# A change to a kernel

A Trainium2 kernel in raw Bass. Each change is traced through the code before it is run; then its result is given, and at the end why.

## The inputs

From the reference program:

~~~python
D_MODEL = 1024
BATCH = 1
SEQ = 512
DEPTH = 1
N_HEADS = 8
QK_NOPE_DIM = 64
QK_ROPE_DIM = 32
V_HEAD_DIM = 64
Q_LORA_RANK = 256
KV_LORA_RANK = 128
ATTN_WIDTH = N_HEADS * V_HEAD_DIM
CONV_WIDTH = 512
CONV_K = 3
N_BRANCH = 2
BRANCH_WIDTH = 512
D_FF = 2816
N_SUB = 3
ROPE_THETA = 10000.0
Q_BLOCK = 128
EPS = 1e-6
IN_COLS = Q_LORA_RANK + KV_LORA_RANK + QK_ROPE_DIM + 3 * CONV_WIDTH + N_BRANCH * D_MODEL
DEPTH_2 = 2
GRID_W = 64
CTX_LEN = 256
EXPAND = 2
D_INNER = EXPAND * D_MODEL
HG_HEAD_DIM = 128
HG_HEADS = D_INNER // HG_HEAD_DIM
HG_STREAMS = 5
FT_GROUPS = 8
FT_GROUP_DIM = D_INNER // FT_GROUPS
CHUNK = 64
N_MIXERS = 2
N_HGRN = (DEPTH_2 + 1) // 2
N_FOURIER = DEPTH_2 // 2
_drawn_inputs = setup_inputs
def setup_inputs(seed=0):
    out = dict(first_inputs(seed))
    for name, value in second_inputs(seed + 1).items():
        if name != "x":
            out[name + "_2"] = value
    return out
def setup_inputs(seed=0):
    import zlib
    import numpy as np
    out = dict(_drawn_inputs(seed))
    spreads = {}
    factors = {'b_ada': 2.951,
     'q_a_norm': 8.0,
     'kv_a_norm': 8.0,
     'q_norm_nope': 8.0,
     'k_norm_nope': 8.0,
     'q_norm_rope': 8.0,
     'k_norm_rope': 8.0,
     'ctx_2': 8.0,
     'c_ctx_2': 8.0,
     'ada_b_2': 7.52,
     'norm_g_2': 4.502,
     'hg_lb_logits_2': 8.0,
     'hg_norm_g_2': 8.0}
    for name, (base, spread) in spreads.items():
        noise = np.random.default_rng([zlib.crc32(name.encode()), seed]).standard_normal(out[name].shape)
        drawn = base * np.exp(spread * noise) if base else spread * noise
        out[name] = __import__('jax').numpy.asarray(drawn.astype(out[name].dtype))
    for name, factor in factors.items():
        out[name] = (out[name] * factor).astype(out[name].dtype)
    return out
~~~

## The kernel

This version passes the check below. Parts that the changes do not touch are left out, as marked.

~~~python
from contextlib import ExitStack
import numpy as np
import concourse.bass as bass
from concourse import mybir
ALU = mybir.AluOpType
ACT = mybir.ActivationFunctionType
AX = mybir.AxisListType
F32 = mybir.dt.float32
F32R = mybir.dt.float32r
I32 = mybir.dt.int32
U8 = mybir.dt.uint8
P = 128
T, TC = 512, 256
D = 1024
KD = D // P
FF = 2816
KF = FF // P
W2S = 3
# ... lines 19 to 21 left out
HG = 16
# ... lines 23 to 25 left out
ATT_SCALE = float((DN + DR) ** -0.5)
NEG = -3.0e38
RING = 3
LEAD = 2
N_FFN = 2 * KF + KD * W2S
N_IN = 4
N_CONV = 12
N_UP = 3
N_GB = 3 * KD
N_OUT = KD
S_FFN1 = 0
S_MIX = S_FFN1 + N_FFN
S_FFN2 = S_MIX + N_IN + N_CONV + N_UP + N_GB + N_OUT
S_HG = S_FFN2 + N_FFN
S_FT = S_HG + 6 * HG
# ... lines 41 to 43 left out
N_VEC = 17
COLS = {}
# ... lines 46 to 54 left out
def build(nc, ws, ada, colsd, constd, maskd, dftcd, dftsd, xd, ctxd, posd, out):
    with ExitStack() as ctx:
        def sem(name):
            return ctx.enter_context(nc.semaphore(name))
        def sb(name, shape, dt=F32, where=ctx):
            return where.enter_context(nc.sbuf_tensor(name, shape, dt))
        raw = sb("raw", [P, RING, D])
# ... lines 62 to 67 stand in the diff
        acc = sb("acc", [P, T])
        rs = sb("rs", [P, T])
        cols = sb("cols", [P, N_COLS])
        cst = sb("cst", [P, len(CONST), P])
        mod = cols[:, COLS["bias"][0]:COLS["bias"][0] + 8 * N_VEC]
        cact = sb("cact", [P, 24])
        coef = sb("coef", [P, 8])
        gain = sb("gain", [P, 8])
        red = sb("red", [P, 8])
        epsc = sb("epsc", [P, 1])
        nt = sb("nt", [P, 2, T])
        sil, s32 = nt[:, 0, :], nt[:, 1, :]
        with ExitStack() as ph:
            sH = sb("sH", [P, KF, T], F32R, ph)
# ... lines 82 to 87 stand in the diff
            pacc = sb("pacc", [P, 2, D], F32, ph)
        ps = ctx.enter_context(nc.psum_tensor("ps", [P, 8, T], F32))
        def col(name, i=0, n=1):
            return cols[:, COLS[name][0] + i:COLS[name][0] + i + n]
        def const(name):
            return cst[:, CONST[name], :]
        loaded = [sem(f"loaded{i}") for i in range(RING)]
        hi_ready = sem("hi_ready")
        lo_ready = sem("lo_ready")
        slot_done = sem("slot_done")
# ... lines 98 to 110 left out
        ada_r = sem("ada_r")
        sq_done = sem("sq_done")
        acc_step = sem("acc_step")
        ms_done = sem("ms_done")
        rs_step = sem("rs_step")
# ... lines 116 to 118 left out
        nl_done = sem("nl_done")
        sil_done = sem("sil_done")
        ffn_mul = sem("ffn_mul")
        ffn_h = sem("ffn_h")
# ... lines 123 to 128 stand in the diff
        def at(s, g=0, per=0):
            return s + g * per
        def split_hi(act, s, g=0, per=0):
            j, n = s % RING, at(s, g, per)
            act.wait_ge(loaded[j], at(16 * (s // RING + 1), g, 16 * per // RING))
            act.wait_ge(slot_done, n + 1)
            act.activation(wh[:, j, :], raw[:, j, :], ACT.Copy).then_inc(hi_ready, 1)
        def split_lo(dve, s, g=0, per=0):
            j, n = s % RING, at(s, g, per)
            dve.wait_ge(hi_ready, n + 1)
            dve.tensor_tensor(wl[:, j, :], raw[:, j, :], wh[:, j, :].bitcast(F32), ALU.subtract).then_inc(lo_ready, 1)
        def products(pe, o, a_hi, a_lo, b_hi, b_lo, start, stop, **kw):
            pe.matmul(o, a_hi, b_hi, start=start, stop=False, **kw)
            pe.matmul(o, a_hi, b_lo, start=False, stop=False, **kw)
            return pe.matmul(o, a_lo, b_hi, start=False, stop=stop, **kw)
        def slot_ready(pe, s, g=0, per=0):
            pe.wait_ge(lo_ready, at(s, g, per) + RING + 1)
        def wait_slot(eng, s, g=0, per=0):
            eng.wait_ge(slot_done, at(s, g, per) + RING + 1)
# ... lines 148 to 156 left out
        def gemm_pair(pe, banks, s, first, xh=hH, xl=hL):
            slot_ready(pe, s)
            slot_ready(pe, s + 1)
            for k in range(KD):
                w = slice(k * P, (k + 1) * P)
                pe.wait_ge(nh_done, first + k + 1)
                for u in range(2):
                    j, o = (s + u) % RING, ps[:, banks[u], :]
                    pe.matmul(o, wh[:, j, w], xh[:, k, :], start=k == 0, stop=False)
                    pe.matmul(o, wl[:, j, w], xh[:, k, :], start=False, stop=False)
                pe.wait_ge(nl_done, first + k + 1)
                for u in range(2):
                    last = pe.matmul(ps[:, banks[u], :], wh[:, (s + u) % RING, w], xl[:, k, :], start=False, stop=k == KD - 1)
            return last
# ... lines 171 to 174 left out
        def norm_pe(pe, m, bank, n=T):
            pe.wait_ge(acc_step, 8 * m + 8)
            pe.matmul(ps[:, bank, 0:n], const("ones"), acc[:, 0:n], start=True, stop=False)
            pe.wait_ge(sq_done, 8 * m + 8)
            pe.matmul(ps[:, bank, 0:n], const("ones"), sq[:, 0:n], start=False, stop=True).then_inc(ms_done, 1)
        def inv_rms_act(act, m, bank, n=T):
            act.wait_ge(ms_done, m + 1)
            act.activation(rs[:, 0:n], ps[:, bank, 0:n], ACT.Ln, bias=epsc[:, :], scale=1.0 / D).then_inc(rs_step, 1)
            act.wait_ge(rs_step, 2 * m + 1)
            act.activation(rs[:, 0:n], rs[:, 0:n], ACT.Exp, scale=-0.5).then_inc(rs_step, 1)
        def norm_act(act, m, bank, shift, n=T, dst=hH):
            inv_rms_act(act, m, bank, n)
            for k in range(KD):
                act.wait_ge(nt_done, 8 * m + k + 1)
                act.activation(dst[:, k, 0:n], nt[:, k % 2, 0:n], ACT.Identity, bias=shift[:, k:k + 1]).then_inc(nh_done, 1)
        def norm_gain(dve, m, w, scale):
            if m:
                dve.wait_ge(nt_done, 8 * m)
            dve.scalar_tensor_tensor(gain[:, :], scale, 1.0, w, ALU.add, ALU.mult).then_inc(gain_done, 1)
        def norm_dve(dve, m, shift, n=T, dh=hH, dl=hL, src=xT):
            dve.wait_ge(rs_step, 2 * m + 2)
            dve.wait_ge(gain_done, m + 1)
            def scaled(k):
                if 8 * m + k >= 2:
                    dve.wait_ge(nl_done, 8 * m + k - 1)
                dve.scalar_tensor_tensor(nt[:, k % 2, 0:n], src[:, k, 0:n], gain[:, k:k + 1], rs[:, 0:n],
                                         ALU.mult, ALU.mult).then_inc(nt_done, 1)
            scaled(0)
            for k in range(KD):
                if k + 1 < KD:
                    scaled(k + 1)
                dve.wait_ge(nh_done, 8 * m + k + 1)
                dve.scalar_tensor_tensor(dl[:, k, 0:n], nt[:, k % 2, 0:n], shift[:, k:k + 1],
                                         dh[:, k, 0:n].bitcast(F32), ALU.add, ALU.subtract).then_inc(nl_done, 1)
        def acc_clear(dve, m):
            if m:
                dve.wait_ge(ms_done, m)
            dve.memset(acc[:, :], 0.0).then_inc(acc_step, 1)
        def acc_add(dve, m, k, n=T):
            dve.wait_ge(sq_done, 8 * m + k + 1)
            dve.wait_ge(acc_step, 8 * m + k + 1)
            dve.tensor_tensor(acc[:, 0:n], acc[:, 0:n], sq[:, 0:n], ALU.add).then_inc(acc_step, 1)
        def square(act, m, k, src, n=T):
            act.wait_ge(acc_step, 8 * m + k + 1)
            act.activation(sq[:, 0:n], src, ACT.Square).then_inc(sq_done, 1)
        def resid_dve(dve, r, bank, o, m):
            dve.wait_ge(coef_done, 1)
            xo = xT[:, bass.ds(o, 1), :].rearrange("p a t -> p (a t)") if not isinstance(o, int) else xT[:, o, :]
            co = coef[:, bass.ds(o, 1)] if not isinstance(o, int) else coef[:, o:o + 1]
            dve.scalar_tensor_tensor(xo, ps[:, bank, :], co, xo, ALU.mult, ALU.add).then_inc(resid, 1)
        def pick(t, o):
            return t[:, o, :] if isinstance(o, int) else t[:, bass.ds(o, 1), :].rearrange("p a t -> p (a t)")
        def collect_pe(pe, job):
            pe.wait_ge(ada_step, 8 * job + 8 + ADA_RING)
            pe.wait_ge(ada_r, 3 * job + 6)
            for j in range(KD):
                last = pe.transpose(ps[:, 6 + j // 4, (j % 4) * P:(j % 4 + 1) * P], aacc[:, j * P:(j + 1) * P], const("ident"))
            last.then_inc(ada_t, 1)
        def collect_dve(dve, c, v):
            dve.wait_ge(ada_t, c + 1)
            if not (isinstance(c, int) and c == 0):
                dve.wait_ge(ada_r, 3 * c)
            for b in range(2):
                dve.tensor_reduce(red[:, 4 * b:4 * b + 4], ps[:, 6 + b, :].rearrange("p (j k) -> p j k", k=P),
                                  AX.X, ALU.add).then_inc(ada_r, 1)
            dve.wait_ge(ada_r, 3 * c + 2)
            if isinstance(v, int):
                dst = mod[:, 8 * v:8 * v + 8]
# ... lines 243 to 249 stand in the diff
            for u in range(2):
                gemm(pe, ps[:, 2 * p + u, :], s0 + 2 * p + u, g, 6, hH, hL).then_inc(slot_done, 1)
        def ffn_pe(pe, i, s0, m):
            pe.wait_ge(ffn_mul, KF * i + 1)
# ... lines 254 to 282 stand in the diff
                split_hi(act, s + LEAD, g, 6)
                wait_slot(act, s, g, 6)
                act.wait_ge(ffn_mul, KF * i + q + 3)
                act.activation(sil, ps[:, 2 * (p % 3), :], ACT.Silu).then_inc(sil_done, 1)
                split_hi(act, s + 1 + LEAD, g, 6)
                act.wait_ge(ffn_mul, KF * i + q + 4)
                act.activation(pick(sH, q), s32, ACT.Copy).then_inc(ffn_h, 1)
# ... lines 290 to 292 left out
            pair_last = KF - 1
            split_hi(act, s0 + 42 + LEAD)
            wait_slot(act, s0 + 42)
            act.wait_ge(ffn_mul, KF * i + pair_last + 3)
            act.activation(sil, ps[:, 0, :], ACT.Silu).then_inc(sil_done, 1)
            split_hi(act, s0 + 43 + LEAD)
# ... lines 299 to 312 stand in the diff
                split_lo(dve, s + 1 + LEAD, g, 6)
                if between:
                    between()
                dve.wait_ge(sil_done, KF * i + q + 1)
                wait_slot(dve, s + 1, g, 6)
                dve.wait_ge(ffn_l, KF * i + q + 1)
                dve.tensor_tensor(s32, sil, ps[:, 2 * p + 1, :], ALU.mult).then_inc(ffn_mul, 1)
# ... lines 320 to 358 stand in the diff
                pool.wait_ge(ada_step, 8 * job + k + 1)
                pool.dma_start(araw[:, k % ADA_RING, :], w).then_inc(ada_ld[k % ADA_RING], 16)
        def ada_sum(dve, job, c, lo, hi):
            per = KD // ADA_RING
            for k in range(lo, hi):
                dve.wait_ge(ada_ld[k % ADA_RING], 16 * per * job + 16 * (k // ADA_RING + 1))
                f = cact[:, c + k:c + k + 1]
                if k == 0:
                    dve.wait_ge(ada_t, job + 2)
                    dve.tensor_scalar(aacc[:, :], araw[:, 0, :], f, None, ALU.mult).then_inc(ada_step, 1)
                else:
                    dve.wait_ge(ada_step, 8 * job + k + ADA_RING)
                    dve.scalar_tensor_tensor(aacc[:, :], araw[:, k % ADA_RING, :], f, aacc[:, :],
                                             ALU.mult, ALU.add).then_inc(ada_step, 1)
        RB = (0, 2 * KD)
# ... lines 374 to 462 left out
        def values_pe(pe, h):
# ... lines 464 to 472 left out
            r = slice(64 * (h % 2), 64 * (h % 2) + 64)
            for n, j in enumerate(T_ORDER):
                pe.wait_ge(at_c, 4 * h + n + 1)
                last = pe.matmul(ps[r, 7, j * P:T], vT[:, j, h * DV:(h + 1) * DV], pt[:, h % 2, TOFF[j]:TOFF[j] + T - j * P],
# ... lines 477 to 483 stand in the diff
                gemm(pe, ps[:, i, :], B0 + i, 0, 0, hH, hL).then_inc(slot_done, 1)
            for i in range(4):
# ... lines 486 to 488 left out
                pe.matmul(ps[:, (7, 7, 0, 1)[i], :], const("bd_rope" if i == 3 else "ones"), csq[:, i % 2, :],
# ... lines 490 to 492 left out
            pe.matmul(ps[:, 2, :], const("rot"), c32[:, 3, :], start=True, stop=True).then_inc(kr_rot, 1)
# ... lines 494 to 568 left out
            for o in range(KD):
# ... lines 570 to 576 left out
                last.then_inc(slot_done, 1)
        def conv_gate_act(act, c):
            wait_slot(act, B_CONV[c] + 2)
            act.wait_ge(cv_step, 7 * c + 1)
            act.activation(cy[:, :], ps[:, CB_BANKS[c][2], :], ACT.Copy).then_inc(cv_g, 1)
        def conv_high_act(act, c):
# ... lines 583 to 589 stand in the diff
            act.activation(cosT[:, :], cosT[:, :], ACT.Abs).then_inc(tb_sin, 1)
            act.wait_ge(tb_step, 10)
            act.activation(cosT[:, :], cosT[:, :], ACT.Sin).then_inc(tb_sin, 1)
            for i in range(4):
                if i:
                    split_hi(act, B0 + i + LEAD)
                wait_slot(act, B0 + i)
                act.activation(c32[:, i, :], ps[:, i, :], ACT.Copy).then_inc(c_sq, 1)
                if i >= 2:
                    act.wait_ge(c_ms, i - 1)
                act.activation(csq[:, i % 2, :], ps[:, i, :], ACT.Square).then_inc(c_sq, 1)
# ... lines 601 to 639 left out
            for h in range(HEADS):
                for i in S_ORDER:
# ... lines 642 to 645 left out
                    act.activation(pr[:, h % 2, POFF[i]:POFF[i] + (i + 1) * P], ps[:, b, c0:c0 + (i + 1) * P], ACT.Exp,
                                   bias=st[:, h % 2, 4 + i:5 + i], scale=ATT_SCALE,
# ... lines 648 to 699 left out
        def mix_dve(dve):
# ... lines 701 to 804 left out
            with dve.Fori(0, 4) as g:
                for t in range(2):
# ... lines 807 to 817 left out
                    dve.tensor_tensor(pick(mL, o), cy[:, :], pick(mH, o).bitcast(F32), ALU.subtract).then_inc(gb_l, 1)
            for o in range(KD):
                split_lo(dve, B_OUT + o + LEAD)
                wait_slot(dve, B_OUT + o)
                dve.scalar_tensor_tensor(xT[:, o, :], ps[:, o, :], mod[:, 40 + o:41 + o], xT[:, o, :], ALU.mult, ALU.add).then_inc(resid, 1)
                if o < KD - 1:
                    acc_add(dve, 2, o)
        def mix_pool(pool):
            pool.wait_ge(rs_step, 4)
            pool.dma_start(sinT[:, :].bitcast(I32), posd.partition_broadcast(P)).then_inc(s_pos, 16)
        W = T + TC
# ... lines 829 to 836 stand in the diff
            sg_f = sb("sg_f", [P, 2, W], F32, ph)
            XL = sb("XL", [P, 2, W], F32, ph)
# ... lines 839 to 848 left out
            zs = sb("zs", [P, T], F32, ph)
# ... lines 850 to 865 stand in the diff
        h_sg = sem("h_sg")
# ... lines 867 to 911 left out
        def hg_slots(i):
            if isinstance(i, int):
                if i == 0:
                    return S_HG + 5, 0, {"f0": 0, "f1": 1, "q": 2, "z": 3, "v": 4}
# ... lines 916 to 940 stand in the diff
            j = s % RING
            for k in range(KD):
                w = slice(k * P, (k + 1) * P)
                last = products(pe, ps[:, bank, TC * half:TC * half + TC], wh[:, j, w], wl[:, j, w], hcH[:, k, :], hcL[:, k, :],
                                k == 0, k == KD - 1, skip_group_check=True)
            return last
# ... lines 947 to 982 left out
        def step_pe(pe, i, more, prev):
# ... lines 984 to 1050 left out
            if more:
                pe.wait_ge(h_q, at(2, i, 1))
                con_pe(pe, s + a["v"], 3, 0).then_inc(slot_done, 1)
            pe.wait_ge(h_st, at(8, i, 8))
            for c in range(4):
                r_ = slice(c * P, (c + 1) * P)
                pe.matmul(ps[:, 7, r_], vt6[:, c, :], scT[:, r_], start=(c == 0), stop=False, skip_group_check=True)
            for d in range(2):
                for c in range(4):
                    r_ = slice(c * P, (c + 1) * P)
# ... lines 1061 to 1080 stand in the diff
            con_pe(pe, s + 4, 3, 0).then_inc(slot_done, 1)
            pe.wait_ge(h_clear, 4)
            step_pe(pe, 0, True, False)
            with pe.Fori(1, HG - 1) as i:
# ... lines 1085 to 1137 left out
        def step_act(act, i, more, prev):
# ... lines 1139 to 1170 left out
            for c in range(3):
# ... lines 1172 to 1176 left out
                act.activation(dst, src, ACT.Copy).then_inc(h_kc, 1)
            split("v")
# ... lines 1179 to 1187 stand in the diff
            for d in range(2):
                if d:
                    split_hi(act, s + d + LEAD)
                gates_act(act, s + d, 0, 0, d)
            split_hi(act, s + 2 + LEAD)
# ... lines 1193 to 1203 left out
            act.activation(sq[:, :], ps[:, 7, :], ACT.Square).then_inc(h_os, 1)
            rms_act(act, last)
            split_hi(act, S_HG + 6 * HG - 1 + LEAD)
# ... lines 1207 to 1213 stand in the diff
            after(dve, h_xc, (2 * NL + 2) * n)
            for d in range(2):
                dve.tensor_scalar((XL[:, 0, :], XR[:, 1, :])[d], sg_f[:, d, :], hcol(lbc, 2, d, n), hcol(lbc, 1, d, n), ALU.mult, ALU.add).then_inc(h_in, 1)
                dve.tensor_scalar(fp[:, d, 0:W], sg_f[:, d, :], hcol(lbc, 1, d, n), hcol(lbc, 0, d, n), ALU.mult, ALU.add).then_inc(h_in, 1)
            dve.wait_ge(h_in, at(4, n, 4))
            dve.wait_ge(h_q, n + 1)
            dve.tensor_tensor(kd[:, :], XL[:, 0, 0:T], XR[:, 1, 0:T], ALU.add).then_inc(h_kd, 1)
# ... lines 1221 to 1315 left out
        def hg_dve(dve):
            dve.wait_ge(ada_r, 51)
# ... lines 1318 to 1325 stand in the diff
            dve.tensor_tensor(lbc[:, 0:2, :], lb.rearrange("p (r n) -> p r n", r=2),
                              lbc[:, 2, :].unsqueeze(1).broadcast_to([P, 2, 32]), ALU.subtract).then_inc(lb_step, 1)
            dve.wait_ge(lb_e, 1)
            dve.tensor_tensor(lbc[:, 2, :], lbc[:, 0, :], lbc[:, 1, :], ALU.add).then_inc(lb_step, 1)
# ... lines 1330 to 1334 left out
            dve.tensor_scalar(lbc[:, 1, :], lbc[:, 0, :], -1.0, 1.0, ALU.mult, ALU.add).then_inc(lb_step, 1)
            dve.tensor_scalar(lbc[:, 2, :], lbc[:, 0, :], 1.0, -1.0, ALU.mult, ALU.add).then_inc(lb_step, 1)
# ... lines 1337 to 1355 left out
            split_lo(dve, S_HG + 6 * HG - 1 + LEAD)
            yl_dve(dve, last)
# ... lines 1358 to 1364 stand in the diff
            rig = XR[:, 1:2, T:].rearrange("p d (b t) -> p d b t", t=2 * lv)[:, :, :, lv:2 * lv]
            if l:
                pool.wait_ge(h_xc, at(2 * l, n, 2 * NL + 2))
            pool.tensor_tensor(lef, lef, spread(blocks_of(l, T, TC, 1)[:, 0:1], lv), ALU.mult).then_inc(h_xc, 1)
            pool.tensor_tensor(rig, rig, spread(blocks_of(l, T, TC, 0)[:, 1:2], lv), ALU.mult).then_inc(h_xc, 1)
        def step_pool(pool, n):
            for l in range(NL):
                lv = 1 << l
                if l:
                    pool.wait_ge(h_f, at(l, n, NL))
                    pool.wait_ge(h_xr, at(l, n, NL))
                else:
                    pool.wait_ge(h_in, at(4, n, 4))
                pool.wait_ge(h_mg, at(3 * l + 3, n, 3 * NL))
                right = halves(XR[:, :, 0:T], lv)[1]
                pool.tensor_tensor(right, right, spread(blocks_of(l, 0, T, 0), lv), ALU.mult).then_inc(h_xr, 1)
                context_level(pool, n, l)
            pool.wait_ge(h_f, at(NL, n, NL))
# ... lines 1383 to 1389 stand in the diff
        with ExitStack() as ph:
            tcH = sb("tcH", [P, 2, TC], F32R, ph)
            tcL = sb("tcL", [P, 2, TC], F32R, ph)
            tsH = sb("tsH", [P, 8, TC], F32R, ph)
            tsL = sb("tsL", [P, 8, TC], F32R, ph)
# ... lines 1395 to 1428 left out
        def ft_in_pe(pe, s, i, first=None):
            if first is not None:
                gemm_pair(pe, (0, 1), s, first).then_inc(slot_done, 2)
            for u in range(2 if first is not None else 0, 4):
                gemm(pe, ps[:, u, :], s + u, i, 6, hH, hL).then_inc(slot_done, 1)
# ... lines 1434 to 1452 left out
        def ft_out_pe(pe, s, i, g):
            slot_ready(pe, s + 1, i, 6)
            pe.wait_ge(fy_l, at(2, g, 2))
            pe.wait_ge(fz_done, at(4, g, 2)) if not isinstance(g, int) or g < FG - 1 else None
            for o in range(KD):
                if o >= 4:
                    pe.wait_ge(resid, at(FT_R + o - 3, g, 8))
                w = slice(o * P, (o + 1) * P)
                for c in range(2):
                    j = (s + c) % RING
                    last = products(pe, ps[:, o % 4, :], wh[:, j, w], wl[:, j, w], fyH[:, c, :], fyL[:, c, :], c == 0, c == 1)
# ... lines 1464 to 1472 stand in the diff
            ft_tokens_pe(pe, 0)
            ft_in_pe(pe, S_FT + 4, 0)
            with pe.Fori(1, FG - 1) as i:
                ft_channels_pe(pe, i)
                ft_out_pe(pe, S_FT + 2, i, i - 1)
                ft_tokens_pe(pe, i)
                pe.wait_ge(resid, i * 8 + FT_R)
# ... lines 1480 to 1486 left out
        def ft_in_act(act, s, i, n, between=None):
# ... lines 1488 to 1499 left out
            for u in range(2):
# ... lines 1501 to 1503 left out
                act.wait_ge(fy_m, n * 2) if not isinstance(n, int) or n else None
                act.activation(fz[:, u, :], ps[:, 2 + u, :], ACT.Silu).then_inc(fz_done, 1)
        def ft_channels_act(act, i):
            for t in range(4):
                act.wait_ge(f1, at(t + 1, i, 4))
                if t == 0:
                    act.wait_ge(f2, i * 2) if not isinstance(i, int) or i else None
                act.activation(aH[:, t, :], ps[:, 4 + t, :], ACT.Copy).then_inc(fa_h, 1)
        def ft_tokens_act(act, i):
            for c in range(2):
                act.wait_ge(fy_m, at(c + 1, i, 2))
                if c == 0:
# ... lines 1516 to 1522 stand in the diff
                act.activation(dst, traw[:, FT_AT[n]:FT_AT[n + 1], :], ACT.Copy).then_inc(ft_th, 1)
            ft_in_act(act, S_FT, 0, 0, table)
            ft_channels_act(act, 0)
            ft_tokens_act(act, 0)
            ft_in_act(act, S_FT + 4, 0, 1)
# ... lines 1528 to 1534 left out
            s = S_FT + 2 + 6 * last
            split_hi(act, s + LEAD)
            ft_channels_act(act, last)
            split_hi(act, s + 1 + LEAD)
            ft_tokens_act(act, last)
# ... lines 1540 to 1546 stand in the diff
                if between:
                    between(u)
            wait_slot(dve, s + 1, i, 6)
            dve.wait_ge(fu_c, at(1, n, 1))
            dve.tensor_tensor(sd[:, 0, :], ps[:, 0, :], us[:, :], ALU.add).then_inc(fu_s, 1)
            dve.tensor_tensor(sd[:, 1, :], ps[:, 0, :], us[:, :], ALU.subtract).then_inc(fu_s, 1)
            dve.wait_ge(fu_s, at(2, n, 2))
            dve.wait_ge(fu_h, at(0, n, 1)) if not isinstance(n, int) or n else None
            dve.tensor_tensor(fd[:, :, 0, :], sd[:, :, 0:TC], sd[:, :, TC:T], ALU.add).then_inc(fu_f, 1)
            dve.tensor_tensor(fd[:, :, 1, :], sd[:, :, 0:TC], sd[:, :, TC:T], ALU.subtract).then_inc(fu_f, 1)
# ... lines 1557 to 1566 left out
        def ft_tokens_dve(dve, i):
            for c in range(2):
                dve.wait_ge(f2, at(c + 1, i, 2))
                dve.wait_ge(fz_done, at(c + 1, i, 2))
                if c == 0:
                    dve.wait_ge(fy_l, i * 2) if not isinstance(i, int) or i else None
                dve.tensor_tensor(by_parity(fy[:, c, :]), ps[:, 4 + c, :].rearrange("p (two m) -> p two m", two=2),
                                  by_parity(fz[:, c, :]), ALU.mult).then_inc(fy_m, 1)
            for c in range(2):
                dve.wait_ge(fy_h, at(c + 1, i, 2))
                dve.tensor_tensor(fyL[:, c, :], fy[:, c, :], fyH[:, c, :].bitcast(F32), ALU.subtract).then_inc(fy_l, 1)
        def ft_out_dve(dve, g, total=False):
            for o in range(KD):
                dve.wait_ge(fo, at(o + 1, g, 8))
# ... lines 1581 to 1591 stand in the diff
                dve.tensor_tensor(lo, traw[:, FT_AT[n]:FT_AT[n + 1], :], hi.bitcast(F32), ALU.subtract).then_inc(ft_tl, 1)
            ft_in_dve(dve, S_FT, 0, 0, table)
            ft_channels_dve(dve, 0)
            ft_tokens_dve(dve, 0)
            ft_in_dve(dve, S_FT + 4, 0, 1)
# ... lines 1597 to 1611 left out
        def ft_pool(pool):
            pool.wait_ge(resid, FT_R)
            for n in range(3):
                src = dftcd if n == 0 else dftsd[:, 4 * n - 4:4 * n, :]
                if n:
# ... lines 1617 to 1625 stand in the diff
            for k in range(KD):
                src_ready(pe, k)
                for a in range(4):
                    last = pe.transpose(ps[:, (5, 6)[k % 2], a * P:(a + 1) * P], xT[:, k, a * P:(a + 1) * P], const("ident"))
# ... lines 1630 to 1643 left out
        def _(sp):
# ... lines 1645 to 1659 left out
            for n in range(N_SLOTS // RING * RING, N_SLOTS):
                sp.wait_ge(lo_ready, n + 1)
                sp.dma_start(raw[:, n % RING, :], ws[n]).then_inc(loaded[n % RING], 16)
# ... lines 1663 to 1666 left out
        def _(pool):
            pool.memset(epsc[:, :], EPS).then_inc(setup, 1)
            pool.wait_ge(s_cact, 1)
            pool.wait_ge(rs_step, 2)
# ... lines 1671 to 1683 stand in the diff
        def _(act):
            act.wait_ge(s_small, 32)
            act.activation(cact[:, :], col("c", 0, 24), ACT.Silu).then_inc(s_cact, 1)
            act.preload_act_table_set(EXP_LN)
            act.wait_ge(setup, 1)
            for k in range(KD):
                act.wait_ge(xt_t, k + 1)
                act.activation(xT[:, k, :], ps[:, k % 4, :], ACT.Copy).then_inc(xt_c, 1)
                act.wait_ge(acc_step, k + 1)
                act.activation(sq[:, :], ps[:, k % 4, :], ACT.Square).then_inc(sq_done, 1)
# ... lines 1694 to 1705 left out
        def _(pe):
# ... lines 1707 to 1716 left out
            for v in range(2):
                pe.wait_ge(s_pacc, 8 * v + 8)
                if v:
                    pe.wait_ge(ada_r, 2)
# ... lines 1721 to 1726 left out
            norm_pe(pe, 2, 0)
            spin_pe(pe, 1, S_FFN2)
# ... lines 1729 to 1735 stand in the diff
            dve.sem_inc(lo_ready, RING)
            dve.sem_inc(h_ms, 1)
            dve.sem_inc(ada_step, ADA_RING)
            dve.sem_inc(ffn_mul, 3)
            dve.sem_inc(ffn_l, 1)
            dve.sem_inc(resid, 2)
# ... lines 1742 to 1790 left out
    at = QR + KVR
# ... lines 1792 to 1835 left out
def host_arrays(i):
# ... lines 1837 to 1839 left out
    ada = np.concatenate([a1, a2])
# ... lines 1841 to 1869 left out
    const = {"ident": np.eye(P, dtype=f), "ones": np.ones((P, P), f), "bd_even": blocks([64, 32, 32]),
# ... lines 1871 to 1897 left out
~~~

## The check

Each version is built for the chip and then run in the instruction-level simulator with its race detector on. The run must end, and the outputs must be finite and agree with the reference within bounds. A version can fail by a data race, a semaphore race, a deadlock, NaN or inf, wrong values, a read of memory that it has not written, or a refusal by the build. The simulator fills memory that was never written with NaN and refuses most reads of bytes that still belong to an earlier tile. The race detector takes semaphore waits and drains, with what follows from them, as order. Queue order serves between TensorE's matmuls and transposes, except in the row-tile case below; on another engine it does not order a compute instruction's write after an earlier compute instruction's read, whatever the distance. It also counts as data races, when nothing orders them, two engines on one PSUM bank and 32-partition quadrant, reads included; two matmuls from different row tiles of one tiling mode into one bank and quadrant; and two Pool instructions in which different Q7 cores both read or both write the same 16 partitions, the cores being counted from each operand's start partition. A wait on an engine's compute instruction covers its earlier compute instructions. Most reads of SBUF or PSUM bytes last written under another tensor's name are refused, padding included.

## Change 1, to the kernel above

~~~diff
--- before.py
+++ after.py
@@ -62,6 +62,13 @@
         wh = sb("wh", [P, RING, D], F32R)
         wl = sb("wl", [P, RING, D], F32R)
         xT = sb("xT", [P, KD, T])
+        with ExitStack() as ph:
+            cin = sb("cin", [P, 2, D], F32, ph)
+            cxT = sb("cxT", [P, KD, TC], F32, ph)
+            cxsq = sb("cxsq", [P, 2, TC], F32, ph)
+            cxacc = sb("cxacc", [P, TC], F32, ph)
+            cxrs = sb("cxrs", [P, TC], F32, ph)
+            cxgain = sb("cxgain", [P, 8], F32, ph)
         hH = sb("hH", [P, KD, T], F32R)
         hL = sb("hL", [P, KD, T], F32R)
         sq = sb("sq", [P, T])
@@ -82,6 +89,10 @@
             sL = sb("sL", [P, KF, T], F32R, ph)
             araw = sb("araw", [P, ADA_RING, D], F32, ph)
             aacc = sb("aacc", [P, D], F32, ph)
+        with ExitStack() as ph:
+            under = sb("under", [P, 2, KF, T], F32, ph)
+            hcH = sb("hcH", [P, KD, TC], F32R, ph)
+            hcL = sb("hcL", [P, KD, TC], F32R, ph)
         with ExitStack() as ph:
             xin = sb("xin", [P, 4, D], F32, ph)
             praw = sb("praw", [P, 8, D], F32, ph)
@@ -123,6 +134,17 @@
         ffn_l = sem("ffn_l")
         resid = sem("resid")
         coef_done = sem("coef_done")
+        s_ctx = sem("s_ctx")
+        cx_t = sem("cx_t")
+        cx_c = sem("cx_c")
+        cx_q = sem("cx_q")
+        cx_a = sem("cx_a")
+        cx_ms = sem("cx_ms")
+        cx_g = sem("cx_g")
+        cx_rs = sem("cx_rs")
+        cx_n = sem("cx_n")
+        cx_h = sem("cx_h")
+        cx_l = sem("cx_l")
         fin_t = sem("fin_t")
         fin_c = sem("fin_c")
         s_out = sem("s_out")
@@ -243,7 +265,8 @@
             else:
                 dst = mod.rearrange("p (v j) -> p v j", j=8)[:, bass.ds(v, 1), :].rearrange("p v j -> p (v j)")
             dve.tensor_tensor(dst, red[:, :], dst, ALU.add).then_inc(ada_r, 1)
-        JOBS = (7, 8)
+        FIRST_JOB = (0, 8)
+        JOB_STEPS = ((0, 2), (2, 3), (3, 4), (4, 5), (5, 6), (6, 7), (7, 8), (8, 8))
         def ffn_pair_pe(pe, i, s0, p, g):
             q = at(p, g, 3)
             pe.wait_ge(ffn_mul, KF * i + q + 1)
@@ -254,29 +277,33 @@
             gemm_pair(pe, (0, 1), s0, 8 * m).then_inc(slot_done, 2)
             for p in range(1, 3):
                 ffn_pair_pe(pe, i, s0, p, 0)
-            collect_pe(pe, JOBS[0] * i)
+            collect_pe(pe, FIRST_JOB[i])
             with pe.Fori(1, 7) as g:
                 for p in range(3):
                     ffn_pair_pe(pe, i, s0, p, g)
-                collect_pe(pe, at(JOBS[0] * i, g, 1))
+                collect_pe(pe, at(FIRST_JOB[i], g, 1))
             pe.wait_ge(ffn_mul, KF * i + 22)
             for u in range(2):
                 gemm(pe, ps[:, u, :], s0 + 42 + u, 0, 0, hH, hL).then_inc(slot_done, 1)
-            with pe.Fori(0, 4) as g:
-                for t in range(2):
-                    pe.wait_ge(resid, at(RB[i] + t + 1, g, 2))
-                    for w in range(W2S):
-                        s = s0 + 44 + 3 * t + w
-                        slot_ready(pe, s, g, 6)
-                        hi = min(KF, 8 * w + 8)
-                        pe.wait_ge(ffn_l, KF * i + hi + 1)
-                        for k in range(8 * w, hi):
-                            c = slice((k - 8 * w) * P, (k - 8 * w + 1) * P)
-                            last = products(pe, ps[:, 2 + t, :], wh[:, s % RING, c], wl[:, s % RING, c],
-                                            sH[:, k, :], sL[:, k, :], k == 0, k == KF - 1)
-                        last.then_inc(slot_done, 1)
-            if i == 1:
-                collect_pe(pe, 14)
+            for o in range(KD):
+                if i == 0 and o == 7:
+                    collect_pe(pe, 7)
+                if i == 1 and o in (1, 2):
+                    context_pe(pe, 4 * o - 4, 4 * o)
+                if i == 1 and o == 3:
+                    pe.wait_ge(cx_a, KD)
+                    pe.matmul(ps[:, 0, 0:TC], const("ones"), cxacc[:, :], start=True, stop=True).then_inc(cx_ms, 1)
+                pe.wait_ge(resid, RB[i] + o + 1)
+                for w in range(W2S):
+                    s = s0 + 44 + 3 * o + w
+                    slot_ready(pe, s)
+                    hi = min(KF, 8 * w + 8)
+                    pe.wait_ge(ffn_l, KF * i + hi + 1)
+                    for k in range(8 * w, hi):
+                        c = slice((k - 8 * w) * P, (k - 8 * w + 1) * P)
+                        last = products(pe, ps[:, 2 + o % 2, :], wh[:, s % RING, c], wl[:, s % RING, c],
+                                        sH[:, k, :], sL[:, k, :], k == 0, k == KF - 1)
+                    last.then_inc(slot_done, 1)
         def ffn_act(act, i, s0, m):
             def pair(p, g, s):
                 q = at(p, g, 3)
@@ -299,14 +326,17 @@
             act.wait_ge(ffn_mul, KF * i + pair_last + 4)
             act.activation(sH[:, pair_last, :], s32, ACT.Copy).then_inc(ffn_h, 1)
             act.preload_act_table_set(EXP_LN)
-            with act.Fori(0, 4) as g:
-                for t in range(2):
-                    for w in range(W2S):
-                        split_hi(act, s0 + 44 + 3 * t + w + LEAD, g, 6)
-                    o = at(t, g, 2)
-                    act.wait_ge(resid, RB[i] + o + 3)
-                    act.wait_ge(acc_step, 8 * (m + 1) + o + 1)
-                    act.activation(sq[:, :], pick(xT, o), ACT.Square).then_inc(sq_done, 1)
+            for o in range(KD):
+                for w in range(W2S):
+                    split_hi(act, s0 + 44 + 3 * o + w + LEAD)
+                if i == 1 and o in (1, 2):
+                    context_squares_act(act, 4 * o - 4, 4 * o)
+                if i == 1 and o == 3:
+                    context_rms_act(act)
+                if i == 1 and o in (4, 5):
+                    context_high_act(act, 4 * o - 16, 4 * o - 12)
+                act.wait_ge(resid, RB[i] + o + 3)
+                square(act, m + 1, o, xT[:, o, :])
         def ffn_dve(dve, i, s0, m):
             def pair(p, g, s, q, between=None):
                 split_lo(dve, s + LEAD, g, 6)
@@ -320,39 +350,88 @@
                 dve.wait_ge(ffn_h, KF * i + q + 1)
                 dve.tensor_tensor(pick(sL, q), s32, pick(sH, q).bitcast(F32), ALU.subtract).then_inc(ffn_l, 1)
             def three(g, c):
-                job = at(JOBS[0] * i, g, 1)
+                job = at(FIRST_JOB[i], g, 1)
                 for p in range(3):
                     pair(p, g, s0 + 2 * p, at(p, g, 3), lambda: ada_sum(dve, job, c, 3 * p, min(3 * p + 3, KD)))
                 collect_dve(dve, at(2, job, 1), at(2, job, 1))
-            with dve.Fori(0, 7 - i) as g:
+            with dve.Fori(0, (7, 5)[i]) as g:
                 three(g, 8 * i)
             if i == 1:
+                three(5, 16)
                 three(6, 16)
             pair(0, 0, s0 + 42, KF - 1)
-            dve.wait_ge(ada_r, (27, 48)[i])
+            dve.wait_ge(ada_r, (27, 51)[i])
             if i:
                 dve.wait_ge(resid, RB[i] + 2)
             dve.tensor_scalar(coef[:, :], mod[:, 8 * (6 * i + 2):8 * (6 * i + 3)], 0.5, None, ALU.mult).then_inc(coef_done, 1)
             acc_clear(dve, m + 1)
             dve.wait_ge(coef_done, CB[i] + 1)
-            if i == 1:
-                ada_sum(dve, 14, 16, 0, KD)
-            def down(g, t):
+            for o in range(KD):
                 for w in range(W2S):
-                    split_lo(dve, s0 + 44 + 3 * t + w + LEAD, g, 6)
-                o = at(t, g, 2)
-                wait_slot(dve, s0 + 44 + 3 * t + 2, g, 6)
-                co = coef[:, o:o + 1] if isinstance(o, int) else coef[:, bass.ds(o, 1)]
-                dve.scalar_tensor_tensor(pick(xT, o), ps[:, 2 + t, :], co, pick(xT, o), ALU.mult, ALU.add).then_inc(resid, 1)
-            with dve.Fori(0, 3) as g:
-                for t in range(2):
-                    down(g, t)
-                    acc_add(dve, m + 1, at(t, g, 2))
-            down(3, 0)
-            acc_add(dve, m + 1, 6)
-            down(3, 1)
-            if i == 1:
-                collect_dve(dve, 16, 16)
+                    split_lo(dve, s0 + 44 + 3 * o + w + LEAD)
+                if i == 0:
+                    ada_sum(dve, 7, 8, *JOB_STEPS[o])
+                    if o == 7:
+                        collect_dve(dve, 9, 9)
+                if i == 1 and o in (1, 2):
+                    context_acc_dve(dve, 4 * o - 4, 4 * o)
+                if i == 1 and o in (4, 5):
+                    context_norm_dve(dve, 4 * o - 16, 4 * o - 12)
+                wait_slot(dve, s0 + 44 + 3 * o + 2)
+                dve.scalar_tensor_tensor(xT[:, o, :], ps[:, 2 + o % 2, :], coef[:, o:o + 1], xT[:, o, :],
+                                         ALU.mult, ALU.add).then_inc(resid, 1)
+                if o < KD - 1:
+                    acc_add(dve, m + 1, o)
+        def context_pe(pe, lo, hi):
+            if lo == 0:
+                pe.wait_ge(s_ctx, 16)
+            for k in range(lo, hi):
+                if k >= 4:
+                    pe.wait_ge(cx_q, k - 3)
+                for a in range(2):
+                    last = pe.transpose(ps[:, 4 + k % 4, a * P:(a + 1) * P], cin[:, a, k * P:(k + 1) * P], const("ident"))
+                last.then_inc(cx_t, 1)
+        def context_squares_act(act, lo, hi):
+            for k in range(lo, hi):
+                act.wait_ge(cx_t, k + 1)
+                act.activation(cxT[:, k, :], ps[:, 4 + k % 4, 0:TC], ACT.Copy).then_inc(cx_c, 1)
+                if k >= 2:
+                    act.wait_ge(cx_a, k - 1)
+                act.activation(cxsq[:, k % 2, :], ps[:, 4 + k % 4, 0:TC], ACT.Square).then_inc(cx_q, 1)
+        def context_acc_dve(dve, lo, hi):
+            for k in range(lo, hi):
+                dve.wait_ge(cx_q, k + 1)
+                if k == 0:
+                    dve.tensor_copy(cxacc[:, :], cxsq[:, 0, :]).then_inc(cx_a, 1)
+                else:
+                    dve.wait_ge(cx_a, k)
+                    dve.tensor_tensor(cxacc[:, :], cxacc[:, :], cxsq[:, k % 2, :], ALU.add).then_inc(cx_a, 1)
+        def context_rms_act(act):
+            act.wait_ge(cx_ms, 1)
+            act.activation(cxrs[:, :], ps[:, 0, 0:TC], ACT.Ln, bias=epsc[:, :], scale=1.0 / D).then_inc(cx_rs, 1)
+            act.wait_ge(cx_rs, 1)
+            act.activation(cxrs[:, :], cxrs[:, :], ACT.Exp, scale=-0.5).then_inc(cx_rs, 1)
+        def context_high_act(act, lo, hi):
+            for k in range(lo, hi):
+                act.wait_ge(cx_n, k + 1)
+                act.activation(hcH[:, k, :], nt[:, k % 2, 0:TC], ACT.Identity, bias=mod[:, 120 + k:121 + k]).then_inc(cx_h, 1)
+        def context_norm_dve(dve, lo, hi):
+            if lo == 0:
+                dve.scalar_tensor_tensor(cxgain[:, :], mod[:, 128:136], 1.0, col("norm_g2", 0, 8), ALU.add, ALU.mult).then_inc(cx_g, 1)
+                dve.wait_ge(cx_g, 1)
+                dve.wait_ge(cx_rs, 2)
+            def scaled(k):
+                if k >= 2:
+                    dve.wait_ge(cx_l, k - 1)
+                dve.scalar_tensor_tensor(nt[:, k % 2, 0:TC], cxT[:, k, :], cxgain[:, k:k + 1], cxrs[:, :],
+                                         ALU.mult, ALU.mult).then_inc(cx_n, 1)
+            scaled(lo)
+            for k in range(lo, hi):
+                if k + 1 < hi:
+                    scaled(k + 1)
+                dve.wait_ge(cx_h, k + 1)
+                dve.scalar_tensor_tensor(hcL[:, k, :], nt[:, k % 2, 0:TC], mod[:, 120 + k:121 + k],
+                                         hcH[:, k, :].bitcast(F32), ALU.add, ALU.subtract).then_inc(cx_l, 1)
         def ada_load(pool, job, v, src):
             for k in range(KD):
                 w = src[v * 8 + k] if isinstance(v, int) else src.rearrange("(v k) p n -> v k p n", k=8)[bass.ds(v, 1), k].rearrange("v p n -> (v p) n")
@@ -477,7 +556,7 @@
                                  start=(n == 0), stop=(n == 3), skip_group_check=True)
             last.then_inc(at_o, 1)
         def mix_pe(pe):
-            norm_pe(pe, 1, 7)
+            norm_pe(pe, 1, 4)
             spin_pe(pe, 0, B0)
             gemm_pair(pe, (0, 1), B0, 8).then_inc(slot_done, 2)
             for i in range(2, 4):
@@ -583,7 +662,7 @@
             act.wait_ge(cv_step, 7 * c + 7)
             act.activation(ocH[:, c, :], cy[:, :], ACT.Copy).then_inc(cv_h, 1)
         def mix_act(act):
-            norm_act(act, 1, 7, mod[:, 24:32])
+            norm_act(act, 1, 4, mod[:, 24:32])
             split_hi(act, B0 + LEAD)
             act.wait_ge(tb_step, 9)
             act.activation(sinT[:, :], cosT[:, :], ACT.Sin).then_inc(tb_sin, 1)
@@ -829,8 +908,6 @@
         NL = len(LEVELS)
         F_AT = [2 * W - (2 * W >> l) for l in range(NL + 1)]
         with ExitStack() as ph:
-            hcH = sb("hcH", [P, KD, TC], F32R, ph)
-            hcL = sb("hcL", [P, KD, TC], F32R, ph)
             mask32 = sb("mask32", [P, NL + 1, P], I32, ph)
             mask = sb("mask", [P, NL + 1, P], U8, ph)
             lbc = sb("lbc", [P, 3, 32], F32, ph)
@@ -850,16 +927,7 @@
             y32 = sb("y32", [P, T], F32, ph)
             yH = sb("yH", [P, T], F32R, ph)
             yL = sb("yL", [P, T], F32R, ph)
-        with ExitStack() as ph:
-            sb("hole_h", [P, 2 * KD * TC], F32, ph)
-            sb("hole_m", [P, 2 * (NL + 1) * P], I32, ph)
-            sb("hole_l", [P, 96], F32, ph)
-            cin = sb("cin", [P, 2, D], F32, ph)
-            cxT = sb("cxT", [P, KD, TC], F32, ph)
-        s_ctx = sem("s_ctx")
         s_mask = sem("s_mask")
-        cx_t = sem("cx_t")
-        cx_c = sem("cx_c")
         lb_step = sem("lb_step")
         lb_e = sem("lb_e")
         h_clear = sem("h_clear")
@@ -916,25 +984,6 @@
                 if i == HG - 1:
                     return S_HG + 4 + 6 * i, 0, {"w": 0}
             return S_HG + 4, i, {"f0": 0, "f1": 1, "w": 2, "q": 3, "z": 4, "v": 5}
-        def context_pe(pe, lo, hi):
-            for k in range(lo, hi):
-                if k >= 4:
-                    pe.wait_ge(sq_done, 32 + k - 3)
-                for a in range(2):
-                    last = pe.transpose(ps[:, 4 + k % 4, a * P:(a + 1) * P], cin[:, a, k * P:(k + 1) * P], const("ident"))
-                last.then_inc(cx_t, 1)
-        def context_act(act):
-            for k in range(KD):
-                act.wait_ge(cx_t, k + 1)
-                act.activation(cxT[:, k, :], ps[:, 4 + k % 4, 0:TC], ACT.Copy).then_inc(cx_c, 1)
-                square(act, 4, k, ps[:, 4 + k % 4, 0:TC], TC)
-            norm_act(act, 4, 6, mod[:, 120:128], TC, hcH)
-        def context_dve(dve):
-            acc_clear(dve, 4)
-            for k in range(KD - 1):
-                acc_add(dve, 4, k, TC)
-            norm_gain(dve, 4, col("norm_g2", 0, 8), mod[:, 128:136])
-            norm_dve(dve, 4, mod[:, 120:128], TC, hcH, hcL, cxT)
         def lat_pe(pe, s, r, bank):
             return gemm(pe, ps[:, bank, :], s, r, 6, hH, hL)
         def con_pe(pe, s, bank, half):
@@ -1061,20 +1110,15 @@
                     last = pe.matmul(ps[:, 7, r_], stS[:, d, c, :], (XR[:, 0, r_], XL[:, 1, r_])[d], start=False, stop=(d == 1 and c == 3), skip_group_check=True)
             last.then_inc(h_o, 1)
         def hg_pe(pe):
-            norm_pe(pe, 3, 2)
-            pe.wait_ge(ada_r, 51)
-            pe.wait_ge(s_ctx, 16)
-            context_pe(pe, 0, 4)
+            norm_pe(pe, 3, 6)
             s = S_HG
-            gemm_pair(pe, (0, 1), s, 24)
-            context_pe(pe, 4, KD)
-            norm_pe(pe, 4, 6, TC)
-            lat_pe(pe, s + 2, 0, 3)
-            pe.wait_ge(nl_done, 40)
-            con_pe(pe, s, 2, 0).then_inc(slot_done, 1)
-            pe.wait_ge(h_sg, 2)
-            con_pe(pe, s + 1, 2, 1).then_inc(slot_done, 1)
-            pe.drain().then_inc(slot_done, 1)
+            pe.wait_ge(cx_l, KD)
+            pe.wait_ge(resid, RB[1] + 2 + KD)
+            for u in range(2):
+                slot_ready(pe, s + u)
+                con_pe(pe, s + u, 2, u)
+            gemm_pair(pe, (0, 1), s, 24).then_inc(slot_done, 2)
+            lat_pe(pe, s + 2, 0, 3).then_inc(slot_done, 1)
             lat_pe(pe, s + 3, 0, 4).then_inc(slot_done, 1)
             lat_pe(pe, s + 4, 0, 5)
             pe.wait_ge(h_q, 1)
@@ -1179,9 +1223,8 @@
             if more:
                 value_act(act, s + a["v"], r, i + 1)
         def hg_act(act):
-            norm_act(act, 3, 2, mod[:, 72:80])
+            norm_act(act, 3, 6, mod[:, 72:80])
             split_hi(act, S_HG + LEAD)
-            context_act(act)
             act.wait_ge(lb_step, 2)
             act.activation(lbc[:, 0:2, :], lbc[:, 0:2, :], ACT.Exp).then_inc(lb_e, 1)
             s = S_HG
@@ -1207,7 +1250,7 @@
             y_act(act, last)
             for k in range(KD):
                 act.wait_ge(resid, HG_R + 8 * last + k + 1)
-                square(act, 5, k, xT[:, k, :])
+                square(act, 4, k, xT[:, k, :])
         def init_dve(dve, n):
             dve.wait_ge(h_sg, at(4, n, 4))
             after(dve, h_o, n)
@@ -1318,8 +1361,7 @@
             norm_gain(dve, 3, col("norm_g2", 0, 8), mod[:, 80:88])
             norm_dve(dve, 3, mod[:, 72:80])
             split_lo(dve, S_HG + LEAD)
-            context_dve(dve)
-            acc_clear(dve, 5)
+            acc_clear(dve, 4)
             lb = col("lb", 0, 64)
             dve.tensor_tensor(lbc[:, 2, :], lb[:, 0:32], lb[:, 32:64], ALU.max).then_inc(lb_step, 1)
             dve.wait_ge(lb_step, 1)
@@ -1358,7 +1400,7 @@
             for o in range(KD):
                 out_dve(dve, last, o)
                 if o:
-                    acc_add(dve, 5, o - 1)
+                    acc_add(dve, 4, o - 1)
         def context_level(pool, n, l):
             lv = 1 << l
             lef = XL[:, 0:1, T:].rearrange("p d (b t) -> p d b t", t=2 * lv)[:, :, :, 0:lv]
@@ -1383,7 +1425,6 @@
             context_level(pool, n, NL)
         def hg_pool(pool):
             pool.wait_ge(rs_step, 8)
-            pool.dma_start(cin[:, :, :], ctxd.rearrange("(a p) d -> p a d", p=P)).then_inc(s_ctx, 16)
             pool.dma_start(mask32[:, :, :], maskd).then_inc(s_mask, 16)
             with pool.Fori(0, HG) as n:
                 step_pool(pool, n)
@@ -1464,9 +1505,9 @@
                 last.then_inc(fo, 1)
             pe.drain().then_inc(slot_done, 2)
         def ft_pe(pe):
-            norm_pe(pe, 5, 0)
+            norm_pe(pe, 4, 0)
             spin_pe(pe, 1, S_FT)
-            ft_in_pe(pe, S_FT, 0, 40)
+            ft_in_pe(pe, S_FT, 0, 32)
             pe.wait_ge(ft_tl, 1)
             ft_channels_pe(pe, 0)
             pe.wait_ge(ft_tl, 3)
@@ -1516,7 +1557,7 @@
                     act.wait_ge(fo, i * 8) if not isinstance(i, int) or i else None
                 act.activation(fyH[:, c, :], fy[:, c, :], ACT.Copy).then_inc(fy_h, 1)
         def ft_act(act):
-            norm_act(act, 5, 0, mod[:, 96:104])
+            norm_act(act, 4, 0, mod[:, 96:104])
             def table(n):
                 act.wait_ge(s_ft, 16 * (n + 1))
                 dst = tcH[:, :, :] if n == 0 else tsH[:, 4 * n - 4:4 * n, :]
@@ -1540,7 +1581,7 @@
             act.preload_act_table_set(EXP_LN)
             for o in range(KD):
                 act.wait_ge(resid, FT_R + 8 * last + o + 1)
-                square(act, 6, o, xT[:, o, :])
+                square(act, 5, o, xT[:, o, :])
         def ft_in_dve(dve, s, i, n, between=None):
             for u in range(2):
                 split_lo(dve, s + u + LEAD, i, 6)
@@ -1581,11 +1622,11 @@
                 dve.scalar_tensor_tensor(xT[:, o, :], ps[:, o % 4, :], mod[:, 112 + o:113 + o], xT[:, o, :],
                                          ALU.mult, ALU.add).then_inc(resid, 1)
                 if total and o:
-                    acc_add(dve, 6, o - 1)
+                    acc_add(dve, 5, o - 1)
         def ft_dve(dve):
-            norm_gain(dve, 5, col("norm_g2", 8, 8), mod[:, 104:112])
-            norm_dve(dve, 5, mod[:, 96:104])
-            acc_clear(dve, 6)
+            norm_gain(dve, 4, col("norm_g2", 8, 8), mod[:, 104:112])
+            norm_dve(dve, 4, mod[:, 96:104])
+            acc_clear(dve, 5)
             def table(n):
                 dve.wait_ge(ft_th, n + 1)
                 hi, lo = (tcH[:, :, :], tcL[:, :, :]) if n == 0 else (tsH[:, 4 * n - 4:4 * n, :], tsL[:, 4 * n - 4:4 * n, :])
@@ -1617,9 +1658,9 @@
                     pool.wait_ge(s_ft, 16 * n)
                 pool.dma_start(traw[:, FT_AT[n]:FT_AT[n + 1], :], src).then_inc(s_ft, 16)
         def final_act(act):
-            inv_rms_act(act, 6, 4)
+            inv_rms_act(act, 5, 4)
         def final_dve(dve):
-            dve.wait_ge(rs_step, 14)
+            dve.wait_ge(rs_step, 12)
             for k in range(KD):
                 dve.scalar_tensor_tensor(xT[:, k, :], xT[:, k, :], col("final_g", k), rs[:, :], ALU.mult, ALU.mult).then_inc(xf_done, 1)
         def finish_pe(pe):
@@ -1671,13 +1712,16 @@
             pool.wait_ge(gain_done, 1)
             with pool.Fori(0, 7) as j:
                 ada_load(pool, j, j, ada[16:72])
+            ada_load(pool, 7, 0, ada[72:120])
             mix_pool(pool)
             pool.wait_ge(rs_step, 6)
             pool.wait_ge(gain_done, 3)
-            with pool.Fori(7, 13) as j:
+            with pool.Fori(8, 13) as j:
                 ada_load(pool, j, j - 7, ada[72:120])
             for j in range(2):
                 ada_load(pool, 13 + j, j, ada[72:120])
+            pool.wait_ge(slot_done, S_FFN2 + 44 + RING)
+            pool.dma_start(cin[:, :, :], ctxd.rearrange("(a p) d -> p a d", p=P)).then_inc(s_ctx, 16)
             hg_pool(pool)
             ft_pool(pool)
         @block.scalar
@@ -1729,7 +1773,7 @@
             ffn_pe(pe, 1, S_FFN2, 2)
             hg_pe(pe)
             ft_pe(pe)
-            norm_pe(pe, 6, 4)
+            norm_pe(pe, 5, 4)
             finish_pe(pe)
         @block.vector
         def _(dve):
~~~

### Trace

1. Hunks in order.
 - `cin`, `cxT`, `cxsq`, `cxacc`, `cxrs`, `cxgain` go into a closed stack before `hH`/`hL`.
 - `under`, `hcH`, `hcL` go into a closed stack beside `sH`, `sL`, `araw`, `aacc`.
 - Eight new `cx_*` semaphores; `s_ctx`, `cx_t`, `cx_c` move up.
 - `JOBS` becomes `FIRST_JOB`/`JOB_STEPS`.
 - The down projection of all three engines is unrolled over `o`, with job 7 in FFN1 and the context norm in FFN2 (banks 0, 4-7).
 - Mix norm moves from bank 7 to 4.
 - The hg block loses `hcH`, `hcL` and the holes; `hg_pe` is reordered, with its norm in bank 6.
 - Norms 5, 6 become 4, 5.
 - Pool loads job 7 before `mix_pool` and `cin` before `hg_pool`.

2. Aliasing at `hH`. In bytes per partition: `cin` 8192 and `cxT` 8192 cover `hH` (16384); `cxsq` 2048, `cxacc` 1024, `cxrs` 1024, `cxgain` 32 lie in `hL`. Can the `cin` DMA land while PE reads `hH`? Pool waits `slot_done >= S_FFN2 + 44 + RING`. `wait_slot` for slot S_FFN2+43 uses that same number, so every up-projection is complete. `cxT` and `cxsq` are written after `cx_t`, which follows `s_ctx`; `cxacc` follows `cx_q`. `cxrs` follows `cx_ms`, and `cxgain` on DVE follows `wait_slot` of o=0..3. All are written under their own names before being read.

3. Return of those bytes to `hH`/`hL` in norm 3. ACT writes `hH` after `nt_done`. DVE issues that only after `rs_step >= 8`, which stems from PE's wait on `acc_step >= 32`. The last `acc_add` (o=6) follows `context_norm_dve(4, 8)`, and a wait covers earlier instructions of that engine. So the DVE reads of `cxT`, `cxrs`, `cxgain` and `nt` are finished before they are overwritten. PE's `cxacc` read is covered by `cx_ms`, then `cx_rs` 2.

4. `hcH`/`hcL`. `under` is 2·22·512·4 = 90112 bytes, the same as `sH`+`sL`. The 16384 bytes above it meet `araw`. Are loads or sums still running there at o=4? DVE passed `ada_r >= 51` before the coefficients. That means collect 16 is done, hence every `araw` read and every `aacc` transpose. ACT's first `hcH` write waits `cx_n`, after that point. The write is safe.

5. Does the hg block, now starting at the base, reach 90112 and overlap `hcH`? Printed: `mask32` and `mask`, `lbc` 384, `sg_f` and `XL` 6144 each, `zs` and three y tensors 8192. Ten lines are left out, so the total cannot be formed; no printed line shows an overlap. This remains a small doubt.

6. Job arithmetic. FFN1: jobs 0..6 in the loop give `ada_r` 27. Job 7's first sum waits `ada_t >= 9` = 2+7. `collect_pe(7)` waits `ada_step` 68 = 4+64 and `ada_r` 27. The sums finish at o=6, and PE collects at o=7. `collect_dve(9, 9)` waits `ada_t` 10 and leaves 30. Loads k=4..7 need only earlier sums. FFN2: `collect_pe(8)` waits 30; jobs 8..12 use c=8; 13 and 14 use c=16; the end is 51. Pool takes `j - 7` = 1..5 for jobs 8..12 and v=0 for job 7. The vectors match `mod` rows 9..16.

7. `resid` and banks 2, 3. Initial 2, so o=0 waits 1, o=2 waits 3 (one real update) and o=7 waits 8 (six). For i=1 add 16: two phases of eight. ACT waits o+3, its own column. This matches.

8. Cycle over o=1, 2? ACT's third split at o=1 is slot s0+50 and needs slot s0+47 released. That is w=0 of o=1, and PE reaches it after `context_pe(0, 4)`, which needs only `s_ctx`. Squares k=2, 3 wait `cx_a` 1, 2 from DVE, which sits after its splits of o=1. At o=2, PE k=4..7 waits `cx_q` 1..4, all from o=1. At o=3, `cx_a` 8 comes from DVE's o=2 part, after splits up to slot s0+53 that need slot s0+50, w=0 of o=2. At o=4, `scaled(0)`, `scaled(1)`, then `cx_h` 1 answered by `cx_n` 1; k=4 waits `cx_l` 3. No cycle.

9. Bank conflicts. Could DVE still be reading 6, 7 from collect 16 when PE transposes k=2? PE at o=0, w=2 waited `ffn_l >= KF*i+23`, whose last increment follows that collect on DVE. Banks 4, 5 are covered likewise. Bank 0 for `cx_ms`: ACT's last Silu precedes the same `ffn_l`. Mix: norm 1 in bank 4 is clear of the job 7 reduction. Bank 7 is used only after `sq_done` 16, whose last square follows `resid` of o=7 and so the collect. ACT's Ln read of bank 4 precedes the `nh_done` that PE waits for.

10. `nt` shared with `sil`/`s32`: at o=4 DVE has passed `wait_slot` of o=0, which PE signalled after `ffn_l >= KF*i+23`. Both halves are free.

11. `hg_pe`. Waits `cx_l` 8 and `resid` 26, so banks 2 and 3 have been read. Slots S_HG, S_HG+1 are split at o=7 (s0+68, s0+69). Both context halves enter bank 2 before any release. The second `start` clears `has_written` over the bank, but the Trainium skill's PSUM page says only bits are cleared, and the first group is already complete. Old increments 1+1+drain 1; new 2+1, the same total. The gates read only after the pair's increment, so the removed `h_sg` wait is not missed. `acc_clear(4)` waits `ms_done` 4, after norms 0..3.

12. Renumbering: `ft_in_pe` first=32, `acc_clear(5)`, final `rs_step` 12 = 2·6, `square` 4 and 5. Context no longer touches `sq_done`, `nt_done` or `nl_done`, so these agree.

13. Legality: DVE and ACT read PSUM, PE takes fp32 `cxacc`, and the DMA fills SBUF only. The context math repeats the earlier norm. The riskiest access is `cin` over `hH`, closed by `pool.wait_ge(slot_done, S_FFN2 + 44 + RING)`; the remaining doubt is the unprinted hg size. The forecast is a pass.

Verdict before the run: it passes the check (chance of passing: 82 in 100).

### Result

The version passed the check. It also gave the right result on a Trainium2 chip.

## Why change 1 passed

A near version failed with a data race:

~~~text
PsumBankConflict: PSUM bank conflict (core 0): DVE READ(ps) and the earlier PE WRITE(ps) both use PSUM bank 7, partitions 0-31, and nothing orders them: the earlier instruction is PE instruction #1711 and engine DVE is only synchronized with PE instructions through #1692.
Prior Instruction I-3337 :  PE Matmult wait:S[acc_step]>=16 out=[dt.float32@ps_set+3584:[[4096, 128], [1, 512]]] in=[dt.float32@acc_set:[[512, 128], [1, 512]], dt.float32@cst_set+128:[[1024, 128], [1, 128]]] start_tensor_calc=True stop_tensor_calc=False tile_size=(128, 128) tile_position=(0, 0) 
[cut]
~~~

From that version to this one:

~~~diff
--- before.py
+++ after.py
@@ -557,5 +557,5 @@
             last.then_inc(at_o, 1)
         def mix_pe(pe):
-            norm_pe(pe, 1, 7)
+            norm_pe(pe, 1, 4)
             spin_pe(pe, 0, B0)
             gemm_pair(pe, (0, 1), B0, 8).then_inc(slot_done, 2)
@@ -663,5 +663,5 @@
             act.activation(ocH[:, c, :], cy[:, :], ACT.Copy).then_inc(cv_h, 1)
         def mix_act(act):
-            norm_act(act, 1, 7, mod[:, 24:32])
+            norm_act(act, 1, 4, mod[:, 24:32])
             split_hi(act, B0 + LEAD)
             act.wait_ge(tb_step, 9)
~~~

The most fragile place is the end of FFN1. Job 7 is now collected inside the down loop: `collect_dve(dve, 9, 9)` reduces banks 6 and 7 at o=7.

`norm_pe` starts on `pe.wait_ge(acc_step, 8 * m + 8)`, 16 for m=1, and its first matmul writes its bank. DVE gives the sixteenth increment with `acc_add` of o=6, before the o=7 collect. PE's last slots of FFN1 need `lo_ready` only through the first split of o=7, which also precedes the collect. So nothing orders that matmul against the reduction.

The near version wrote bank 7. The message names the PE matmul with `acc_step>=16` and a DVE read of bank 7; the read is likely the second `tensor_reduce`. Different addresses would not help: the message and the Trainium skill's PSUM page apply the rule by bank and quadrant.

`norm_pe(pe, 1, 4)` and `norm_act(act, 1, 4, ...)` avoid it. Bank 4's last FFN1 users precede the `ffn_l` value 23 that PE awaited. Mix work comes after the wait `sq_done` 16, whose last square follows `resid` of o=7, hence the collect.

In the kernel before the change bank 7 was safe: the last FFN1 collect preceded the down phase, behind that same `ffn_l` wait.

The trace in hindsight. The forecast was right. Step 9 decided it: it set bank 4 apart from the job 7 reduction and tied later use of bank 7 to `sq_done` 16.

Step 8 has false counts. "ACT's third split at o=1 is slot s0+50 and needs slot s0+47": it is s0+51, needing s0+48, w=1 of o=1. "splits up to slot s0+53 that need slot s0+50, w=0 of o=2": they reach s0+54, needing s0+51, w=1 of o=2. No cycle follows from the right values either.

Step 5 rested on left-out lines; the simulator pass settles that no overlap harmed this build there. No step examined norm 3 in bank 6.

To carry over. When a PSUM reduction moves later into a loop, check the next writer of its bank against the exact semaphore value it awaits: an accumulator count reached one iteration earlier does not cover the reduction.
